# A change to a kernel

A Trainium2 kernel in raw Bass. Each change is traced through the code before it is run; then its result is given, and at the end why.

## The inputs

From the reference program:

~~~python
D_MODEL = 1024
BATCH = 1
SEQ = 512
DEPTH = 2
GRID_W = 64
CTX_LEN = 256
HEAD_DIM = 128
A_Q_HEADS = 4
A_KV_HEADS = 2
B_Q_HEADS = 4
B_KV_HEADS = 2
A_GROUP = A_Q_HEADS // A_KV_HEADS
B_GROUP = B_Q_HEADS // B_KV_HEADS
A_QW = A_Q_HEADS * HEAD_DIM
A_KVW = A_KV_HEADS * HEAD_DIM
B_QW = B_Q_HEADS * HEAD_DIM
B_KVW = B_KV_HEADS * HEAD_DIM
ATTN_SECTIONS = (A_QW, A_KVW, A_KVW, B_QW, B_KVW, B_KVW)
ATTN_IN = A_QW + 2 * A_KVW + B_QW + 2 * B_KVW
ATTN_MIX = A_QW + B_QW
ATTN_SCALE = HEAD_DIM ** -0.5
Q_BLOCK = 128
WINDOW = 128
ROPE_THETA = 10000.0
ROPE_AXIS_DIM = HEAD_DIM // 2
GLA_HEADS = 4
GLA_KEY_DIM = D_MODEL // 2
GLA_VAL_DIM = D_MODEL
GLA_DK = GLA_KEY_DIM // GLA_HEADS
GLA_DV = GLA_VAL_DIM // GLA_HEADS
GLA_IN = 2 * GLA_KEY_DIM + 2 * GLA_VAL_DIM
GLA_GATE_RANK = 16
GLA_GATE_NORM = 16.0
GLA_CHUNK = 64
D_FF = 2816
CONV_W = 3
N_ATTN_LAYERS = (DEPTH + 1) // 2
N_GLA_LAYERS = DEPTH // 2
DEEPNORM_ALPHA = (2 * DEPTH) ** 0.25
EPS = 1e-6
def setup_inputs(seed: int = 0) -> dict:
    key = jax.random.key(seed)
    ks = jax.random.split(key, 23)
    def nrm(k, shape, scale):
        return jax.random.normal(k, shape, jnp.float32) * scale
    d, f = D_MODEL, D_FF
    na, ng = N_ATTN_LAYERS, N_GLA_LAYERS
    return {
        'x': nrm(ks[0], (BATCH, SEQ, d), 1.0),
        'c': nrm(ks[1], (BATCH, d), 1.0),
        'ctx': nrm(ks[2], (BATCH, CTX_LEN, d), 1.0),
        'c_ctx': nrm(ks[3], (d,), 1.0),
        'ada_w': nrm(ks[4], (DEPTH, d, 6 * d), 0.5 * d ** -0.5),
        'ada_b': nrm(ks[5], (DEPTH, 6 * d), 0.01),
        'ln_g': 1.0 + nrm(ks[6], (DEPTH, 2, d), 0.02),
        'ln_b': nrm(ks[7], (DEPTH, 2, d), 0.02),
        'ffn_w_up': nrm(ks[8], (DEPTH, d, 2 * f), d ** -0.5),
        'ffn_conv_w': nrm(ks[9], (DEPTH, CONV_W, 2 * f), CONV_W ** -0.5),
        'ffn_conv_b': nrm(ks[10], (DEPTH, 2 * f), 0.01),
        'ffn_w_down': nrm(ks[11], (DEPTH, f, d), DEEPNORM_BETA * f ** -0.5),
        'attn_w_in': nrm(ks[12], (na, d, ATTN_IN), d ** -0.5),
        'attn_q_norm': 1.0 + nrm(ks[13], (na, HEAD_DIM), 0.02),
        'attn_k_norm': 1.0 + nrm(ks[14], (na, HEAD_DIM), 0.02),
        'attn_sink': nrm(ks[15], (na, B_Q_HEADS), 0.5),
        'attn_w_out': nrm(ks[16], (na, ATTN_MIX, d), DEEPNORM_BETA * ATTN_MIX ** -0.5),
        'gla_w_in': nrm(ks[17], (ng, d, GLA_IN), d ** -0.5),
        'gla_w_a1': nrm(ks[18], (ng, 2, d, GLA_GATE_RANK), d ** -0.5),
        'gla_w_a2': nrm(ks[19], (ng, 2, GLA_GATE_RANK, GLA_KEY_DIM), GLA_GATE_RANK ** -0.5),
        'gla_b_a': 1.0 + nrm(ks[20], (ng, 2, GLA_KEY_DIM), 0.5),
        'gla_head_norm': 1.0 + nrm(ks[21], (ng, GLA_DV), 0.02),
        'gla_w_out': nrm(ks[22], (ng, GLA_VAL_DIM, d), DEEPNORM_BETA * GLA_VAL_DIM ** -0.5),
    }
def setup_inputs(seed=0):
    import zlib
    import numpy as np
    out = dict(_drawn_inputs(seed))
    spreads = {}
    factors = {'ctx': 4.134,
     'c_ctx': 3.07,
     'ada_b': 8.0,
     'ffn_conv_b': 25.443,
     'attn_q_norm': 8.0,
     'attn_k_norm': 8.0,
     'attn_sink': 64.0,
     'gla_w_a1': 3.751,
     'gla_w_a2': 3.864,
     'gla_b_a': 3.005,
     'gla_head_norm': 46.752}
    for name, (base, spread) in spreads.items():
        noise = np.random.default_rng([zlib.crc32(name.encode()), seed]).standard_normal(out[name].shape)
        drawn = base * np.exp(spread * noise) if base else spread * noise
        out[name] = jnp.asarray(drawn.astype(out[name].dtype))
    for name, factor in factors.items():
        out[name] = (out[name] * factor).astype(out[name].dtype)
    return out
~~~

## The kernel

This version passes the check below. Parts that the changes do not touch are left out, as marked.

~~~python
from contextlib import ExitStack, nullcontext
import concourse.bass as bass
from concourse import mybir
FP32 = mybir.dt.float32
FP32R = mybir.dt.float32r
ALU = mybir.AluOpType
ACT = mybir.ActivationFunctionType
AX = mybir.AxisListType
P = 128
D_MODEL = 1024
KT = D_MODEL // P
LAT = 512
CTX = 256
TOK = LAT + CTX
# ... lines 15 to 23 left out
GLA_HEADS = 4
GLA_RANK = 16
GLA_CHUNK = 128
GLA_LEVELS = 7
# ... lines 28 to 36 left out
S_FFN0 = S_ATTN_OUT + KT
N_FFN = 2 * FT + KT * len(FF_GROUPS)
# ... lines 39 to 46 stand in the diff
ADA_TILES = 48
SH1, SC1, G1, SH2, SC2, G2 = range(0, ADA_TILES, KT)
PAIR_AFTER = (3, 4, 6, 7, 9, 10, 12, 13, 14)
FIRST_PAIRS = [(first + 2 * m) // 2 for m in range(KT // 2) for first in (SH1, SC1)]
# ... lines 51 to 59 left out
class Order:
    def __init__(self, engine, sem):
        self.engine, self.sem, self.n, self.extra = engine, sem, 0, 0
# ... lines 63 to 66 left out
    def wait(self, value=None):
        self.engine.wait_ge(self.sem, self.n + self.extra if value is None else value)
    def enter(self, i, per):
        self.extra, self.start, self.per = i * per, self.n, per
# ... lines 71 to 77 stand in the diff
        def place(name, shape, dtype=FP32, at=None):
            size = 4
            for n in shape:
                size *= n
            where = top[0] if at is None else at
# ... lines 83 to 86 left out
        x_at = top[0]
        x_hi = place("x_hi", [KT, TOK], FP32R)
        x_lo = place("x_lo", [KT, TOK], FP32R)
        hid_at = top[0]
        hid_hi = place("hid_hi", [KT, TOK], FP32R)
# ... lines 92 to 97 stand in the diff
        ada_w = [place(f"ada_w{j}", [2, KT * P]) for j in range(2)]
        ada_w += [nc.alloc_sbuf_tensor_at(f"ada_w{j + 2}", [P, 2, KT * P], FP32, offset=hid_at + 8 * KT * P * j)
# ... lines 100 to 109 left out
        eye = place("eye", [P])
# ... lines 111 to 116 left out
        def scratch(at, *shapes, dtype=FP32):
            got = []
            for name, shape in shapes:
                size = 4
                for n in shape:
                    size *= n
                got.append(nc.alloc_sbuf_tensor_at(name, [P, *shape], dtype, offset=at))
                at += (size + 31) // 32 * 32
            assert at <= nc.sbuf_usable_end, (shapes, at, nc.sbuf_usable_end)
            return got, at
# ... lines 127 to 148 left out
        [q_in0], q_in_end = scratch(k_out_end + GLA_LEVELS * P, ("q_in0", [LAT]))
        assert q_in_end <= cond_rep_at + 8 * KT * P
        [q_in1, o_buf], _ = scratch(gla_at, ("q_in1", [LAT]), ("o_buf", [2, LAT]))
        q_in = [q_in0, q_in1]
        sides2 = nc.alloc_sbuf_tensor_at("sides2", [P, 2, LAT], FP32, offset=raw_at + 3 * 4 * KT * P)
# ... lines 154 to 162 stand in the diff
                 "hid_ready", "act_seq", "dve_seq", "pool_seq", "out_done", "ssq_done", "squared", "normed",
                 "roped", "rope_p", "v_turned", "v_copied", "score_done", "shift_done", "exp_done",
                 "probs_done", "turned", "turn_copied", "pv_done", "pv_copied", "o_hi", "residual", "summed",
                 "stat_done", "h_ready", "mod_f", "x_hi_done", "centred", "std_done", "lin_done", "silu_done",
                 "acc_free", "hid_split", "a2_in", "level_in", "level_done", "low_done", "logit_done",
                 "abs_done", "log_done", "ld_done", "diff_done", "fade_done", "sides_done", "gram_done",
                 "level_used", "q_diff", "q_exp", "q_done", "k_diff", "k_exp", "k_done", "k_turned",
# ... lines 170 to 181 stand in the diff
                return ATTN_SCALE
            return head_r[:, u["q"], u["q0"] // P:u["q0"] // P + 1]
        def tile_of(n, tokens):
            return h_res[:, bass.ds(n, 1), 0:tokens].rearrange("p a b -> p (a b)")
# ... lines 186 to 193 left out
        BLOCK_LEVEL = 5
        SCAN = ((4, 5, 0, 1, 2), (5, 4, 3, 2, 1))
        STATE = ((3, 0, 1, 2, 3), (0, 3, 2, 1, 0))
# ... lines 197 to 200 left out
        def spread_r(a, b):
            return pm[2][:, a:b]
# ... lines 203 to 209 stand in the diff
            return pm[0][:, 512 * (n % 2):512 * (n % 2) + LAT]
        def segments(b, z, h, src=None):
            m = 1 << b
            v = (cum[:, z, h, 0:LAT] if src is None else src).rearrange("p (n t) -> p n t", t=2 * m)
# ... lines 214 to 218 left out
        def _(sp):
            sp.dma_start(vec[:, :], vec_in).then_inc(sem["vec_in"], 16)
            sp.dma_start(cond_rep[0:1, :, :], rep_in).then_inc(sem["rep_in"], 16)
            def slab_load(s, slot):
                if not (isinstance(s, int) and s < 4):
                    sp.wait_ge(sem["split_lo"], s - 3)
                sp.dma_start(raw[slot][:, :], slabs_in[s]).then_inc(raw_in[slot], 16)
            def ada_load(n, slot, taken=None):
                sp.wait_ge(sem["ada_taken"], n - 1 if taken is None else taken)
                sp.dma_start(ada_w[slot][:, :, :].rearrange("p a b -> p (a b)"), ada_in[n]).then_inc(ada_in_sem[slot], 16)
            for m in range(KT // 2):
                for j in (2 * m + 1, 2 * m):
                    sp.dma_start(ada_w[j][:, :, :].rearrange("p a b -> p (a b)"), (first_in[m] if j % 2 == 0 else ada_in[FIRST_PAIRS[j]])).then_inc(
                        ada_first[j], 16)
                    if j % 2 == 1:
                        sp.dma_start(h_res[:, 2 * m:2 * m + 2, :], x_in[:, 2 * m:2 * m + 2, :]).then_inc(x_loaded[m], 16)
# ... lines 235 to 239 left out
            sp.dma_start(rope[:, :, :], rope_in).then_inc(sem["const_in"], 16)
# ... lines 241 to 254 left out
            sp.dma_start(eye[:, :], eye_in).then_inc(sem["const_in"], 16)
            sp.dma_start(band[:, :], band_in).then_inc(sem["const_in"], 16)
# ... lines 257 to 286 left out
            for i in range(12, 17):
                for u in range(4):
                    slab_load(4 * i + u + S_FFN0, u)
                    if u % 2 == 1 and 2 * i + u // 2 + 19 < ADA_TILES:
# ... lines 291 to 307 stand in the diff
            for n in range(KT):
                sp.wait_ge(sem["h_ready"], 3 * KT + n + 1)
                sp.dma_start(out[:, n, :], h_res[:, n, 0:LAT]).then_inc(sem["out_done"], 16)
            sp.wait_ge(sem["out_done"], 16 * KT)
        @block.tensor
        def _(pe):
            def slab(base, i, u, hi, lo, tokens, tiles=KT, ready=None, value=0):
                s = base + u + i * 4
                slot, out_p = (base + u) % 2, pm[(base + u) % 2]
                pe.wait_ge(sem["split_lo"], s + 1)
                if not (isinstance(s, int) and s < 2):
                    pe.wait_ge(sem["psum_free"], s - 1)
                for k in range(tiles):
                    if ready is not None:
                        pe.wait_ge(ready, value + k + 1)
                    ks = slice(k * P, (k + 1) * P)
                    for w, x in ((w_hi, hi), (w_hi, lo), (w_lo, hi)):
                        for a, b in HALVES if tokens == TOK else HALVES[:1]:
                            last = pe.matmul(out_p[:, a:b], w[slot][:, ks], x[:, k, a:b],
                                             start=(k == 0 and w is w_hi and x is hi),
                                             stop=(k == tiles - 1 and w is w_lo))
                last.then_inc(sem["slab_done"], 1)
            def first_slabs(base, hi, lo, tokens, tiles, before=None):
                for n, (k, ready, value) in enumerate(tiles):
                    if before is not None:
                        before(n)
                    if n == 0:
                        pe.wait_ge(sem["split_lo"], base + 2)
                        if base > 0:
                            pe.wait_ge(sem["psum_free"], base)
                    pe.wait_ge(ready, value)
                    ks = slice(k * P, (k + 1) * P)
                    for slot in (base % 2, (base + 1) % 2):
# ... lines 341 to 345 left out
                        if n == KT - 1:
                            last.then_inc(sem["slab_done"], 1)
# ... lines 348 to 351 left out
            def stats(c, tokens=TOK):
                pe.wait_ge(sem["added"], KT * (c + 1))
# ... lines 354 to 365 left out
            pe.wait_ge(sem["rep_in"], 16)
# ... lines 367 to 401 left out
            pe.wait_ge(sem["psum_free"], N_ATTN_IN)
# ... lines 403 to 413 left out
                last.then_inc(sem["key_r"], 1)
# ... lines 415 to 471 left out
            def first_down(s, tokens, tiles, hidden):
# ... lines 473 to 481 left out
                pe.wait_ge(sem["split_lo"], s + 1)
                pe.wait_ge(sem["psum_free"], s - 1)
# ... lines 484 to 486 left out
                pe.wait_ge(sem["split_lo"], s + 2)
                pe.wait_ge(sem["psum_free"], s)
# ... lines 489 to 491 left out
                tile(0, tiles - 1).then_inc(sem["slab_done"], 1)
                for k in range(tiles - 3, tiles):
                    last = tile(1, k)
                last.then_inc(sem["slab_done"], 1)
# ... lines 496 to 512 left out
            def logits(j):
                z, h = j // GLA_HEADS, j % GLA_HEADS
                if j == 0:
                    pe.wait_ge(sem["low_done"], 1)
                    pe.wait_ge(sem["a2_in"], 16)
# ... lines 518 to 531 left out
            with pe.Fori(0, 2) as i:
                def turn_v(u):
                    pe.wait_ge(sem["psum_free"], S_GLA_V + u + 1 + 4 * i)
                    pe.wait_ge(sem["v_copied"], TOK // P + u - 1 + 4 * i)
                    for t in range(TOK // P):
                        last = pe.transpose(pm[2 + u % 2][:, t * P:(t + 1) * P], v_turn[:, u % 2, t * P:(t + 1) * P],
                                            eye[:, :])
                    last.then_inc(sem["v_turned"], 1)
                for u in range(4):
                    slab(S_GLA_V, i, u, x_hi, x_lo, TOK)
# ... lines 542 to 550 stand in the diff
                pe.wait_ge(sem["k_done"], q + 1)
                if q >= 1:
# ... lines 553 to 559 stand in the diff
                pe.wait_ge(sem["k_copied"], q + 1)
                if h >= 1:
# ... lines 562 to 598 left out
            def head_mean(h):
# ... lines 600 to 602 left out
                for vt in range(2):
# ... lines 604 to 612 stand in the diff
                    if h >= 1 and b in (1, 2):
                        head_output(h - 1, (2 * b - 2, 2 * b - 1))
# ... lines 615 to 628 left out
            first_slabs(S_GLA_OUT, o_hi2, o_lo2, LAT, [(k, sem["o_ready"], k + 1) for k in range(KT)],
# ... lines 630 to 636 left out
        def _(act):
            order = Order(act, sem["act_seq"])
# ... lines 639 to 651 stand in the diff
                    evacuate(s, i, u, pm[(base + u) % 2])
            act.wait_ge(sem["vec_in"], 16)
            act.activation(cond[:, :, :].rearrange("p a b -> p (a b)"), col("cond", 0, 2 * KT), ACT.Silu).then_inc(
                sem["cond_done"], 1)
            for c in range(2):
                act.wait_ge(sem["rep_spread"], c + 1)
                act.activation(cond_rep[:, c, :], pm[c][:, :], ACT.Silu).then_inc(sem["rep_done"], 1)
            for s in range(2):
                split(s, s)
            def modulate(n, first, tokens, scale, shift):
                act.wait_ge(sem["x_ready"], first + n - 3)
# ... lines 663 to 666 left out
            def high_part(n, first, tokens):
                act.wait_ge(sem["mod_f"], first + n + 1)
                act.activation(x_hi[:, n, 0:tokens], mod_t[:, n % 4, 0:tokens], ACT.Copy).then_inc(sem["x_hi_done"], 1)
# ... lines 670 to 679 left out
            def copy_qkv(s, i, u, src):
                act.activation(qkv[:, s, :], src[:, 0:TOK], ACT.Copy).then_inc(sem["psum_free"], 1)
# ... lines 682 to 688 left out
            for t in range(TOK // P):
                act.wait_ge(sem["v_turned"], t + 1)
                act.activation(v_tok[:, t, :], pm[t % 2][:, 0:4 * P], ACT.Copy).then_inc(sem["v_copied"], 1)
            def copy_turned(n):
                width = len(UNITS[n]["tiles"]) * P
                act.wait_ge(sem["turned"], n + 1)
                act.activation(probs_t[:, n % 2, 0:width], pm[n % 3][:, 0:width], ACT.Copy).then_inc(sem["turn_copied"], 1)
            def out_hi(n):
                u = UNITS[n]
                act.wait_ge(sem["pv_done"], n + 1)
                act.activation(x_hi[:, u["out"], u["q0"]:u["q0"] + P], weighed(n), ACT.Copy).then_inc(
# ... lines 700 to 722 left out
            def residual_phase(base, layer, part, tokens, norm=None):
                act.wait_ge(sem["ada_taken"], 12 if base == S_ATTN_OUT else 24 * (layer + 1))
                def evacuate(s, i, u, src):
# ... lines 726 to 733 left out
                    last.then_inc(sem["psum_free"], 1)
# ... lines 735 to 766 left out
            def ffn(base, layer, tokens):
                s0 = base
                done = FT * layer
                for g, tiles in enumerate(FF_GROUPS):
                    with act.Fori(0, tiles // 2) as i:
                        for u in range(4):
                            def evacuate(s, i, u, src):
# ... lines 774 to 782 left out
                                if u % 2 == 1:
                                    act.wait_ge(sem["psum_free"], s)
                                    act.activation(acc_g[:, 0:tokens], acc_g[:, 0:tokens], ACT.Silu).then_inc(
                                        sem["silu_done"], 1)
                                    act.wait_ge(sem["acc_free"], pair + 2)
                                    act.activation(hid_hi[:, bass.ds(2 * i + u // 2, 1), 0:tokens],
                                                   hid_f[:, 0:tokens].rearrange("p (a b) -> p a b", a=1), ACT.Copy).then_inc(sem["hid_split"], 1)
# ... lines 790 to 796 left out
            def take_low(s, i, u, src):
                act.activation(low[0:2 * GLA_RANK, :], src[0:2 * GLA_RANK, 0:TOK], ACT.Copy).then_inc(sem["psum_free"], 1)
                act.wait_ge(sem["psum_free"], s + 1)
                act.sem_inc(sem["low_done"], 1)
            def take_key(s, i, u, src):
                act.activation(gla_k[:, u - 1, :], src[:, 0:TOK], ACT.Copy).then_inc(sem["psum_free"], 1)
# ... lines 803 to 816 left out
            def take_query(s, i, u, src):
                act.activation(gla_q[:, u - 1 - GLA_HEADS, :], src[:, 0:LAT], ACT.Copy, scale=P ** -0.5).then_inc(sem["psum_free"], 1)
            step(S_GLA, 0, 0, take_low)
            for n in range(2 * GLA_HEADS):
                step(S_GLA, 0, n + 1, take_key if n < GLA_HEADS else take_query)
# ... lines 822 to 828 stand in the diff
                def copy_value(u):
                    act.wait_ge(sem["v_turned"], TOK // P + u + 1 + 4 * i)
                    act.activation(gla_v[:, :, bass.ds(4 * P * i + u * P, P)],
# ... lines 832 to 847 stand in the diff
                sem["decay_done"], 1)
            act.wait_ge(sem["decay_done"], 1)
            act.activation(chunk_sum[:, :, :, :].rearrange("p a b c -> p (a b c)"),
                           chunk_sum[:, :, :, :].rearrange("p a b c -> p (a b c)"), ACT.Copy, scale=INV).then_inc(
                sem["decay_done"], 1)
            act.wait_ge(sem["decay_done"], 2)
            act.wait_ge(sem["slab_done"], S_GLA_OUT)
# ... lines 855 to 865 left out
            def copy_keys(q):
                act.wait_ge(sem["k_turned"], q + 1)
                if q == 0:
# ... lines 869 to 876 stand in the diff
                act.activation(q_in[0][:, :], cum[:, 0, h, 0:LAT], ACT.Exp, scale=INV)
# ... lines 878 to 880 left out
                last.then_inc(sem["q_exp"], 1)
# ... lines 882 to 887 stand in the diff
                    act.wait_ge(sem["o_done"], h - 1)
                act.activation(pairs[:, h % 2, :], level_bank(n), ACT.Copy, scale=2.0).then_inc(sem["level_used"], 1)
# ... lines 890 to 895 left out
            def output_std(h):
# ... lines 897 to 899 left out
                act.activation(o_r[:, :], pm[1][:, 512:1024], ACT.Sqrt, bias=col("eps")).then_inc(sem["o_std"], 1)
            def finish_head(h):
                for vt in range(2):
                    act.wait_ge(sem["o_gated"], 2 * h + vt + 1)
                    act.activation(o_hi2[:, 2 * h + vt, :], o_buf[:, vt, :], ACT.Copy).then_inc(sem["o_hi_done"], 1)
            def level_decay(m):
                if m >= GLA_HEADS * GLA_LEVELS:
# ... lines 907 to 912 stand in the diff
                act.wait_ge(sem["level_used"], n)
                for p0 in range(0, P, m):
                    f0 = p0 ^ m
                    last = act.activation(chunks(pairs[p0:p0 + m, h % 2, :])[:, :, f0:f0 + m],
# ... lines 917 to 920 left out
            level_decay(1)
# ... lines 922 to 927 stand in the diff
                        copy_keys(2 * h)
# ... lines 929 to 933 left out
                    if b == 4:
                        copy_keys(2 * h + 1)
                        if h + 1 < GLA_HEADS:
# ... lines 937 to 947 stand in the diff
            norm_phase(2, LAT)
# ... lines 949 to 951 left out
        def _(dve):
            order = Order(dve, sem["dve_seq"])
            def rest(s, nxt, i=0):
# ... lines 955 to 965 stand in the diff
            dve.memset(mean_w[:, :], 1.0 / D_MODEL).then_inc(sem["ones_done"], 1)
# ... lines 967 to 979 left out
            def take_pair(tile, src):
                got = mods[:, :, :, :].rearrange("p l n c -> p (l n) c")[:, bass.ds(tile, 2), :]
                bias = col("ada_b", tile, 2).unsqueeze(2).to_broadcast([P, 2, 2])
                dve.tensor_tensor(got, src, bias, ALU.add).then_inc(
# ... lines 984 to 988 left out
            dve.wait_ge(sem["vec_in"], 16)
            dve.tensor_scalar(col("sink", 0, N_HEADS), col("sink", 0, N_HEADS), -1.0, None, ALU.mult).then_inc(
                sem["sink_done"], 1)
# ... lines 992 to 1001 left out
            def take_first(n):
# ... lines 1003 to 1007 left out
                dve.tensor_scalar(mods[:, 0, SC1 + n, :], ada_raw[:, m % 2, half, :], col("ada_b", SC1 + n), 1.0,
                                  ALU.add, ALU.add).then_inc(sem["ada_taken"], 1)
# ... lines 1010 to 1028 left out
                dve.wait_ge(sem["psum_free"], h + 1)
# ... lines 1030 to 1062 left out
                dve.wait_ge(sem["key_r"], h + 1)
# ... lines 1064 to 1114 left out
            def residual_phase(base, tokens, scale, norm=None, beside=None, per=0):
                first = done[0]
# ... lines 1117 to 1119 left out
                def evacuate(s, i, u, src):
                    n = 4 * i + u
                    dve.wait_ge(sem["psum_free"], s + 1)
# ... lines 1123 to 1128 left out
                            dve.wait_ge(sem["added"], KT * norm + n)
                        dve.tensor_tensor(sum1[:, 0:tokens], sum1[:, 0:tokens], tile_of(n, tokens), ALU.add).then_inc(
                            sem["added"], 1)
                if base + KT == N_SLABS or base == S_ATTN_OUT:
                    for j in range(8):
                        step(base + j, 0, 0, lambda s, i, u, src, j=j: evacuate(s, 0, j, src),
                             first=norm is not None and j == 7)
# ... lines 1136 to 1196 left out
            def ffn(base, layer, tokens):
                s0 = base
                done = FT * layer
                for g, tiles in enumerate(FF_GROUPS):
# ... lines 1201 to 1206 left out
                    with nullcontext(0) if unrolled else dve.Fori(0, tiles // 2) as i0:
                      for i in range(tiles // 2) if unrolled else (i0,):
                        if not unrolled:
                            order.enter(i, 4 + per)
                        for u in range(4):
                            def evacuate(s, i, u, src):
# ... lines 1213 to 1228 left out
                                last.then_inc(sem["psum_free"], 1)
                                if u % 2 == 1:
                                    dve.wait_ge(sem["psum_free"], s + 1)
# ... lines 1232 to 1273 left out
            step(S_GLA, 0, 0)
            for n in range(2 * GLA_HEADS):
                step(S_GLA, 0, n + 1)
# ... lines 1277 to 1288 stand in the diff
            dve.wait_ge(sem["level_in"], 16)
            dve.tensor_copy(level[:, :, :], level_f[:, :, :]).then_inc(sem["level_done"], 1)
            dve.wait_ge(sem["level_done"], 1)
            def level_diff(m):
# ... lines 1293 to 1295 left out
                if m >= 3:
                    dve.wait_ge(sem["gram_done"], LEVELS * ((m - 3) // GLA_LEVELS) + (m - 3) % GLA_LEVELS + 2)
                for z in range(2):
                    left, right, mid = segments(b, z, h)
                    to_left, _, _ = segments(b, z, h, sides(m)[:, z, :])
                    _, to_right, _ = segments(b, z, h, sides(m)[:, 1 - z, :])
# ... lines 1302 to 1312 left out
            def scan(q):
# ... lines 1314 to 1317 left out
                for j in range(5):
                    n = 5 * q + j
                    dst, src = state(z, STATE[z][j]), state_sum(j)
                    if j == 0:
                        dve.tensor_copy(dst, src).then_inc(sem["s_done"], 1)
                    else:
                        dve.wait_ge(sem["s_done"], n)
                        c = SCAN[z][j]
                        dve.scalar_tensor_tensor(dst, state(z, STATE[z][j - 1]), decay[:, z, h, c:c + 1], src,
                                                 ALU.mult, ALU.add).then_inc(sem["s_done"], 1)
            def output_rms(h):
                dve.wait_ge(sem["o_std"], h + 1)
                dve.reciprocal(o_r[:, :], o_r[:, :]).then_inc(sem["o_rms"], 1)
            def scale_output(h):
                dve.wait_ge(sem["o_rms"], h + 1)
                for vt in range(2):
                    dve.scalar_tensor_tensor(o_buf[:, vt, :], pm[3][:, 512 * vt:512 * (vt + 1)], col("head_norm", vt),
                                             o_r[:, :], ALU.mult, ALU.mult).then_inc(sem["o_scaled"], 1)
# ... lines 1336 to 1345 left out
            def fade_queries(h):
                dve.wait_ge(sem["q_exp"], h + 1)
                for z in range(2):
# ... lines 1349 to 1354 stand in the diff
                        sem["o_gated"], 1)
# ... lines 1356 to 1359 left out
            for h in range(GLA_HEADS):
                for b in range(GLA_LEVELS):
                    m = GLA_LEVELS * h + b
# ... lines 1363 to 1368 stand in the diff
                        dve.copy_predicated(chunks(pairs[:, h % 2, :]),
# ... lines 1370 to 1400 left out
        def _(pool):
            order = Order(pool, sem["pool_seq"])
            def low_part(first, tokens):
                for n in range(KT):
                    pool.wait_ge(sem["x_hi_done"], first + n + 1)
                    pool.tensor_tensor(x_lo[:, n, 0:tokens], mod_t[:, n % 4, 0:tokens], x_hi[:, n, 0:tokens].bitcast(FP32),
                                       ALU.subtract).then_inc(sem["x_ready"], 1)
            for s in range(N_ATTN_IN):
                if s < 6:
                    pool.wait_ge(sem["psum_free"], s + 1)
# ... lines 1411 to 1413 left out
            def sums_phase(c, tokens):
                order.mark(pool.memset(sum2[:, 0:tokens], 0.0))
                order.wait()
                for n in range(KT):
# ... lines 1418 to 1420 left out
                    pool.tensor_tensor(sum2[:, 0:tokens], sum2[:, 0:tokens], sq_t[:, n % 2, 0:tokens],
                                       ALU.add).then_inc(sem["summed"], 1)
# ... lines 1423 to 1432 left out
def _units():
    heads = [("b", h) for h in range(N_HEADS)] + [("a", h) for h in range(N_HEADS)]
    for group, h in heads:
        kv = h // (N_HEADS // N_KV)
        for q0 in (0, P, LAT, 2 * P, 3 * P, LAT + P):
# ... lines 1438 to 1446 left out
            spans, at = [], 0
            for a, b in keys:
                while a < b:
                    n = min(b - a, 512 - at % 512)
                    spans.append((at, a, a + n))
                    at, a = at + n, a + n
# ... lines 1453 to 1457 left out
def _slabs(attn_w_in, attn_w_out, gla_w_in, gla_w_a1, gla_w_out, ffn_w_up, ffn_w_down):
    import numpy as np
    def cut(w, n, rows=None):
        w = w[:, n * P:(n + 1) * P] if rows is None else w[rows[0] * P:rows[1] * P, n * P:(n + 1) * P]
        full = np.zeros((KT * P, P), w.dtype)
        full[:w.shape[0], :w.shape[1]] = w
        return full.reshape(KT, P, P).transpose(1, 0, 2).reshape(P, KT * P)
    def ffn(layer):
        got, first = [], 0
        for tiles in FF_GROUPS:
            for j in range(first, first + tiles):
                got += [cut(ffn_w_up[layer], j), cut(ffn_w_up[layer], FT + j)]
            got += [cut(ffn_w_down[layer], n, (first, first + tiles)) for n in range(KT)]
            first += tiles
# ... lines 1472 to 1480 stand in the diff
           attn_w_in, attn_q_norm, attn_k_norm, attn_sink, attn_w_out,
           gla_w_in, gla_w_a1, gla_w_a2, gla_b_a, gla_head_norm, gla_w_out):
    import numpy as np
# ... lines 1484 to 1490 left out
    got = run_bass_kernel_spmd(nc, [arrays], core_ids=[0]).results[0]["out"]
# ... lines 1492 to 1496 left out
def _arrays(np, x, c, ctx, c_ctx, ada_w, ada_b, ln_g, ln_b, ffn_w_up, ffn_conv_w, ffn_conv_b, ffn_w_down,
# ... lines 1498 to 1504 left out
        _columns(gla_b_a), _columns(gla_head_norm), np.full((P, 1), EPS, np.float32)], axis=1)
# ... lines 1506 to 1508 left out
    cond_rep = np.stack([c[0], c_ctx]).reshape(1, 2, D_MODEL)
# ... lines 1510 to 1515 stand in the diff
    angle = np.concatenate([(t // GRID_W).astype(np.float32)[:, None] * freq,
                            (t % GRID_W).astype(np.float32)[:, None] * freq], axis=-1).T
    rope = np.stack([np.concatenate([np.cos(angle)] * 2), np.concatenate([np.sin(angle), -np.sin(angle)])], axis=1)
    q, k = np.arange(P)[:, None], np.arange(3 * P)[None, :] - P
    band = np.where(np.abs(k - q) <= WINDOW, 0.0, MASKED)
    first, second = np.arange(P)[:, None], np.arange(P)[None, :]
    level = []
    for b in range(GLA_LEVELS):
        m = 1 << b
        pair = (first // (2 * m) == second // (2 * m)) & (first // m != second // m)
# ... lines 1526 to 1532 stand in the diff
~~~

## The check

Each version is built for the chip and then run in the instruction-level simulator with its race detector on. The run must end, and the outputs must be finite and agree with the reference within bounds. A version can fail by a data race, a semaphore race, a deadlock, NaN or inf, wrong values, a read of memory that it has not written, or a refusal by the build. The simulator fills memory that was never written with NaN and refuses most reads of bytes that still belong to an earlier tile.

## Change 1, to the kernel above

~~~diff
--- before.py
+++ after.py
@@ -39,8 +39,7 @@
 S_GLA = S_FFN0 + N_FFN
 S_GLA_Q = S_GLA + 1 + GLA_HEADS
 S_GLA_V = S_GLA_Q + GLA_HEADS
-S_GLA_G = S_GLA_V + KT
-S_GLA_OUT = S_GLA_G + KT
+S_GLA_OUT = S_GLA_V + KT
 S_FFN1 = S_GLA_OUT + KT
 S_LAST_UP = S_FFN0 + 2 * (FF_GROUPS[0] + FF_GROUPS[1]) + 2 * KT
 N_SLABS = S_FFN1 + N_FFN
@@ -71,7 +70,7 @@
     def leave(self, count):
         assert self.n - self.start == self.per, (self.n - self.start, self.per)
         self.n, self.extra = self.start + self.per * count, 0
-def trunk(nc, x_in, vec_in, rep_in, slabs_in, first_in, ada_in, rope_in, band_in, eye_in, a2_in, level_in, out):
+def trunk(nc, x_in, vec_in, rep_in, slabs_in, gates_in, first_in, ada_in, rope_in, band_in, eye_in, a2_in, level_in, out):
     ctx = ExitStack()
     with ctx:
         top = [(nc.sbuf_base + 31) // 32 * 32]
@@ -92,6 +91,7 @@
         hid_lo = place("hid_lo", [KT, TOK], FP32R)
         raw_at = top[0]
         raw = [place(f"raw{j}", [KT * P]) for j in range(4)]
+        w_at = top[0]
         w_hi = [place(f"w_hi{j}", [KT * P], FP32R) for j in range(2)]
         w_lo = [place(f"w_lo{j}", [KT * P], FP32R) for j in range(2)]
         ada_at = top[0]
@@ -154,9 +154,14 @@
         k_tok = nc.alloc_sbuf_tensor_at("k_tok", [P, 5, P], FP32, offset=raw_at)
         [level_f], _ = scratch(gla_at, ("level_f", [GLA_LEVELS, P]))
         [chunk_sum, decay], _ = scratch(sums_at, ("chunk_sum", [2, GLA_HEADS, 6]), ("decay", [2, GLA_HEADS, 6]))
-        [o_hi2, o_lo2], at = scratch(x_at, ("o_hi2", [KT, LAT]), ("o_lo2", [KT, LAT]), dtype=FP32R)
-        [pairs, sides0, sides1, o_r], _ = scratch(
-            at, ("pairs", [2, LAT]), ("sides0", [2, LAT]), ("sides1", [2, LAT]), ("o_r", [LAT]))
+        [o_hi2], at = scratch(x_at, ("o_hi2", [KT, LAT]), dtype=FP32R)
+        [pairs, o_r], at = scratch(at, ("pairs", [2, LAT]), ("o_r", [LAT]))
+        assert at <= x_at + 4 * KT * TOK
+        [sides0, sides1], at = scratch(x_at + 4 * KT * TOK, ("sides0", [2, LAT]), ("sides1", [2, LAT]))
+        [o_lo2], at = scratch(at, ("o_lo2", [KT, LAT]), dtype=FP32R)
+        assert at <= hid_at
+        x_sum = [nc.alloc_sbuf_tensor_at(f"x_sum{k}", [P, LAT], FP32, offset=w_at + 4 * KT * P * (1, 3, 0, 2)[k // 2]
+                                         + 4 * LAT * (k % 2)) for k in range(KT)]
         pm = [ctx.enter_context(nc.psum_tensor(f"pm{j}", [P, 1024], FP32)) for j in range(4)]
         names = ["split_hi", "split_lo", "slab_done", "psum_free", "ada_done", "ada_taken", "rep_in", "rep_done", "rep_spread",
                  "vec_in", "const_in", "cond_done", "ones_done", "x_ready",
@@ -170,12 +175,13 @@
                  "k_copied", "s_prod", "s_done", "decay_done", "o_done", "o_sq", "o_ssq", "o_spread",
                  "o_r_copied", "o_std", "o_rms", "o_scaled", "o_gated", "o_hi_done", "o_ready", "exp_sink",
                  "var_done", "std2", "less_mean", "mean_done", "rms_done", "spread", "r_done", "squared_h",
-                 "added", "sink_done", "key_r"]
+                 "added", "sink_done", "key_r", "x_sum", "gate_done", "gate_copied", "gate_open"]
         sem = {n: ctx.enter_context(nc.semaphore(n)) for n in names}
         raw_in = [ctx.enter_context(nc.semaphore(f"raw_in{j}")) for j in range(4)]
         ada_in_sem = [ctx.enter_context(nc.semaphore(f"ada_in{j}")) for j in range(2)]
         x_loaded = [ctx.enter_context(nc.semaphore(f"x_loaded{j}")) for j in range(KT // 2)]
         ada_first = [ctx.enter_context(nc.semaphore(f"ada_first{j}")) for j in range(8)]
+        gate_in = [ctx.enter_context(nc.semaphore(f"gate_in{j}")) for j in range(2)]
         block = ctx.enter_context(nc.Block())
         def unit_scale(u):
             if u["sink"] is not None:
@@ -203,7 +209,12 @@
         def spread_m(a, b):
             return pm[3][:, a:b]
         def state_sum(j):
-            return (pm[1][:, 256 * j:256 * (j + 1)] if j < 4 else pm[2][:, TOK:TOK + 256])
+            return (pm[1][:, 256 * j:256 * (j + 1)] if j < 4 else pm[2][:, 0:256])
+        def turned_key(j):
+            return pm[2][:, j * P:(j + 1) * P] if j < 4 else pm[1][:, 0:P]
+        gate_bank = pm[2][:, LAT:2 * LAT]
+        def gate_raw(i):
+            return raw[1 + i % 2]
         def sides(m):
             return (sides0, sides1, sides2)[m % 3]
         def level_bank(n):
@@ -291,17 +302,29 @@
                         ada_load(2 * i + u // 2 + 19, 1 - u // 2)
             sp.wait_ge(sem["ada_taken"], ADA_TILES)
             sp.dma_start(a2[0:2 * GLA_RANK, :, :], a2_in).then_inc(sem["a2_in"], 16)
-            with sp.Fori(23, 29) as i:
+            with sp.Fori(23, S_GLA_OUT // 4) as i:
                 for u in range(4):
                     slab_load(4 * i + u, u)
+            slab_load(S_GLA_OUT - 1, 0)
+            def gate_load(i):
+                if i < 2:
+                    sp.wait_ge(sem["split_lo"], S_GLA_OUT - 3 + i)
+                else:
+                    sp.wait_ge(sem["gate_done"], i - 1)
+                sp.dma_start(gate_raw(i)[:, :], gates_in[i]).then_inc(gate_in[i % 2], 16)
+            gate_load(0)
+            gate_load(1)
             sp.wait_ge(sem["v_copied"], TOK // P + 8)
             sp.dma_start(level_f[:, :, :], level_in).then_inc(sem["level_in"], 16)
-            for u in range(3):
-                slab_load(4 * 29 + u, u)
+            for i in range(2, KT):
+                gate_load(i)
+            for u in range(2):
+                sp.wait_ge(sem["gate_done"], KT - 1 + u)
+                slab_load(S_GLA_OUT + u, 1 + u)
             sp.wait_ge(sem["gram_done"], LEVELS * GLA_HEADS)
-            slab_load(4 * 29 + 3, 3)
+            slab_load(S_GLA_OUT + 2, 3)
             sp.wait_ge(sem["s_prod"], 2 * GLA_HEADS)
-            with sp.Fori(30, N_SLABS // 4) as i:
+            with sp.Fori((S_GLA_OUT + 3) // 4, N_SLABS // 4) as i:
                 for u in range(4):
                     slab_load(4 * i + u, u)
             slab_load(N_SLABS - 1, (N_SLABS - 1) % 4)
@@ -542,9 +565,6 @@
                     if u >= 1:
                         turn_v(u - 1)
                 turn_v(3)
-            with pe.Fori(0, 2) as i:
-                for u in range(4):
-                    slab(S_GLA_G, i, u, x_hi, x_lo, LAT)
             pe.wait_ge(sem["psum_free"], S_GLA_OUT)
             pe.wait_ge(sem["v_copied"], TOK // P + 8)
             def turn_keys(q):
@@ -553,7 +573,7 @@
                     pe.wait_ge(sem["k_copied"], q)
                     pe.wait_ge(sem["s_done"], 5 * q)
                 for j, c in enumerate(SCAN[q % 2]):
-                    last = pe.transpose(pm[2][:, j * P:(j + 1) * P], k_out[:, c * P:(c + 1) * P], eye[:, :])
+                    last = pe.transpose(turned_key(j), k_out[:, c * P:(c + 1) * P], eye[:, :])
                 last.then_inc(sem["k_turned"], 1)
             def chunk_states(q):
                 h = q // 2
@@ -604,9 +624,25 @@
                     last = pe.matmul(pm[1][:, 512:1024], rms_w[:, 0:1].to_broadcast([P, P]), o_buf[:, vt, :],
                                      start=(vt == 0), stop=(vt == 1))
                 last.then_inc(sem["o_ssq"], 1)
+            def gate_tiles(step_):
+                i = step_ // 3
+                if i >= KT:
+                    return
+                first = 3 * (step_ % 3)
+                if first == 0:
+                    pe.wait_ge(gate_in[i % 2], 16 * (i // 2 + 1))
+                    if i >= 1:
+                        pe.wait_ge(sem["gate_copied"], i)
+                for k in range(first, min(first + 3, KT)):
+                    pe.wait_ge(sem["x_sum"], k + 1)
+                    last = pe.matmul(gate_bank, gate_raw(i)[:, k * P:(k + 1) * P], x_sum[k][:, :],
+                                     start=(k == 0), stop=(k == KT - 1))
+                if first + 3 >= KT:
+                    last.then_inc(sem["gate_done"], 1)
             gram(0, 0)
             for h in range(GLA_HEADS):
                 for b in range(GLA_LEVELS):
+                    gate_tiles(GLA_LEVELS * h + b)
                     gram(h, b + 1)
                     if b == 0:
                         turn_keys(2 * h)
@@ -639,13 +675,13 @@
             def split(s, slot):
                 act.wait_ge(raw_in[slot % 4], 16 * (s // 4 + 1) if isinstance(s, int) else s)
                 act.activation(w_hi[slot % 2][:, :], raw[slot % 4][:, :], ACT.Copy).then_inc(sem["split_hi"], 1)
-            def step(base, i, u, evacuate, first=False):
+            def step(base, i, u, evacuate, first=False, ahead=True):
                 s = base + u + 4 * i
                 act.wait_ge(sem["slab_done"], s + 1)
                 if first:
                     evacuate(s, i, u, pm[(base + u) % 2])
                 nxt = base + u + 2
-                if not (isinstance(s, int) and s + 2 >= N_SLABS):
+                if ahead and not (isinstance(s, int) and s + 2 >= N_SLABS):
                     act.wait_ge(raw_in[nxt % 4], 16 * (nxt // 4 + 1) + 16 * i)
                     act.activation(w_hi[nxt % 2][:, :], raw[nxt % 4][:, :], ACT.Copy).then_inc(sem["split_hi"], 1)
                 if not first:
@@ -822,7 +858,7 @@
                 if n % 2 == 0:
                     softplus(n // 2)
             act.wait_ge(sem["ld_done"], 2 * GLA_HEADS)
-            with act.Fori(0, 2) as i:
+            for i in range(2):
                 def take_value(s, i, u, src):
                     act.wait_ge(sem["v_turned"], TOK // P + u - 1 + 4 * i)
                     act.activation(v_turn[:, u % 2, :], src[:, 0:TOK], ACT.Copy).then_inc(sem["psum_free"], 1)
@@ -832,16 +868,10 @@
                                    pm[2 + u % 2][:, 0:TOK].rearrange("p (a b) -> p a b", b=P), ACT.Copy).then_inc(
                         sem["v_copied"], 1)
                 for u in range(4):
-                    step(S_GLA_V, i, u, take_value)
+                    step(S_GLA_V, i, u, take_value, ahead=4 * i + u + 2 < KT)
                     if u >= 1:
                         copy_value(u - 1)
                 copy_value(3)
-            def take_gate(s, i, u, src):
-                act.activation(gla_g[:, bass.ds(4 * i + u, 1), :], src[:, 0:LAT].rearrange("p (a b) -> p a b", a=1),
-                               ACT.Silu).then_inc(sem["psum_free"], 1)
-            with act.Fori(0, 2) as i:
-                for u in range(4):
-                    step(S_GLA_G, i, u, take_gate)
             INV = 1.0 / 16.0
             act.activation(decay[:, :, :, :].rearrange("p a b c -> p (a b c)"),
                            chunk_sum[:, :, :, :].rearrange("p a b c -> p (a b c)"), ACT.Exp, scale=INV).then_inc(
@@ -869,8 +899,8 @@
                     act.wait_ge(sem["split_lo"], S_GLA_OUT)
                 else:
                     act.wait_ge(sem["s_prod"], q)
-                act.activation(k_tok[:, :, :], pm[2][:, 0:5 * P].rearrange("p (a b) -> p a b", b=P), ACT.Copy).then_inc(
-                    sem["k_copied"], 1)
+                act.activation(k_tok[:, 0:4, :], pm[2][:, 0:4 * P].rearrange("p (a b) -> p a b", b=P), ACT.Copy)
+                act.activation(k_tok[:, 4, :], turned_key(4), ACT.Copy).then_inc(sem["k_copied"], 1)
             def query_decay(h):
                 if h >= 1:
                     act.wait_ge(sem["o_done"], h)
@@ -882,6 +912,8 @@
             def diagonal(h):
                 n = LEVELS * h
                 act.wait_ge(sem["gram_done"], n + 1)
+                if h == 0:
+                    act.wait_ge(sem["x_sum"], KT)
                 if h >= 1:
                     act.wait_ge(sem["level_used"], n)
                 if h >= 2:
@@ -907,6 +939,15 @@
                     return
                 act.wait_ge(sem["diff_done"], m + 1)
                 act.activation(sides(m)[:, :, :], sides(m)[:, :, :], ACT.Exp, scale=INV).then_inc(sem["fade_done"], 1)
+            def copy_gate(step_):
+                i = step_ // 3 - 1
+                if step_ % 3 == 0 and 0 <= i < KT:
+                    act.wait_ge(sem["gate_done"], i + 1)
+                    act.activation(gla_g[:, i, :], gate_bank, ACT.Copy).then_inc(sem["gate_copied"], 1)
+            def open_gate(h):
+                act.wait_ge(sem["gate_copied"], 2 * h + 2)
+                act.activation(gla_g[:, 2 * h:2 * h + 2, :], gla_g[:, 2 * h:2 * h + 2, :], ACT.Silu).then_inc(
+                    sem["gate_open"], 1)
             def block_copy(h, b):
                 n, m = LEVELS * h + b + 1, 1 << b
                 act.wait_ge(sem["gram_done"], n + 1)
@@ -922,6 +963,7 @@
             for h in range(GLA_HEADS):
                 for b in range(GLA_LEVELS):
                     level_decay(GLA_LEVELS * h + b + 2)
+                    copy_gate(GLA_LEVELS * h + b)
                     if b == 0:
                         diagonal(h)
                     if b == 1:
@@ -937,11 +979,17 @@
                             key_decay(2 * h + 2)
                     if h >= 1 and b == 5:
                         output_std(h - 1)
+                        open_gate(h - 1)
+                    if h == GLA_HEADS - 1 and b == 4:
+                        for s in range(S_GLA_OUT, S_GLA_OUT + 2):
+                            act.wait_ge(sem["gate_done"], KT)
+                            split(s, s)
                     if b >= BLOCK_LEVEL:
                         block_copy(h, b)
                     if h >= 1 and b == 6:
                         finish_head(h - 1)
             square_output(GLA_HEADS - 1)
+            open_gate(GLA_HEADS - 1)
             output_std(GLA_HEADS - 1)
             finish_head(GLA_HEADS - 1)
             residual_phase(S_GLA_OUT, 1, G1, LAT, norm=2)
@@ -955,11 +1003,11 @@
                 dve.wait_ge(sem["split_hi"], s + 1)
                 dve.tensor_tensor(w_lo[nxt % 2][:, :], raw[nxt % 4][:, :], w_hi[nxt % 2][:, :].bitcast(FP32),
                                   ALU.subtract).then_inc(sem["split_lo"], 1)
-            def step(base, i, u, evacuate=None, first=False):
+            def step(base, i, u, evacuate=None, first=False, ahead=True):
                 s = base + u + 4 * i
                 if first:
                     evacuate(s, i, u, pm[(base + u) % 2])
-                if not (isinstance(s, int) and s + 2 >= N_SLABS):
+                if ahead and not (isinstance(s, int) and s + 2 >= N_SLABS):
                     rest(s + 2, base + u + 2)
                 if evacuate is not None and not first:
                     evacuate(s, i, u, pm[(base + u) % 2])
@@ -1277,12 +1325,17 @@
                 if n % 2 == 0:
                     decays(n)
                     decays(n + 1)
-            with dve.Fori(0, 2) as i:
-                for u in range(4):
-                    step(S_GLA_V, i, u)
-            with dve.Fori(0, 2) as i:
-                for u in range(4):
-                    step(S_GLA_G, i, u)
+            for n in range(KT - 2):
+                step(S_GLA_V, n // 4, n % 4)
+            def join(k):
+                dve.tensor_tensor(x_sum[k][:, :], x_hi[:, k, 0:LAT].bitcast(FP32), x_lo[:, k, 0:LAT].bitcast(FP32),
+                                  ALU.add).then_inc(sem["x_sum"], 1)
+            dve.wait_ge(sem["slab_done"], S_GLA_OUT - 1)
+            for k in range(KT // 2):
+                join(k)
+            dve.wait_ge(sem["slab_done"], S_GLA_OUT)
+            for k in range(KT // 2, KT):
+                join(k)
             dve.wait_ge(sem["psum_free"], S_GLA_OUT)
             dve.wait_ge(sem["v_copied"], TOK // P + 8)
             dve.wait_ge(sem["decay_done"], 2)
@@ -1349,6 +1402,7 @@
                     last = dve.tensor_tensor(q_in[z][:, :], q_in[z][:, :], gla_q[:, h, :], ALU.mult)
                 last.then_inc(sem["q_done"], 1)
             def gate_output(h):
+                dve.wait_ge(sem["gate_open"], h + 1)
                 for vt in range(2):
                     dve.wait_ge(sem["o_scaled"], 2 * h + vt + 1)
                     dve.tensor_tensor(o_buf[:, vt, :], o_buf[:, vt, :], gla_g[:, 2 * h + vt, :], ALU.mult).then_inc(
@@ -1363,6 +1417,8 @@
                     level_diff(m + 2)
                     level_sides(m + 1)
                     n = LEVELS * h + b + 1
+                    if h == GLA_HEADS - 1 and b >= BLOCK_LEVEL:
+                        rest(S_GLA_OUT + b - BLOCK_LEVEL, S_GLA_OUT + b - BLOCK_LEVEL)
                     if b < BLOCK_LEVEL:
                         dve.wait_ge(sem["gram_done"], n + 1)
                         dve.wait_ge(sem["level_used"], n)
@@ -1472,9 +1528,9 @@
         return got
     got = [cut(attn_w_in[0], n) for n in ATTN_COLS] + [cut(attn_w_out[0], n) for n in range(KT)] + ffn(0)
     rank = np.concatenate([gla_w_a1[0, 0], gla_w_a1[0, 1]], axis=1)
-    got += [cut(rank, 0)] + [cut(gla_w_in[0], n) for n in (*range(4, 8), *range(0, 4), *range(8, 24))]
+    got += [cut(rank, 0)] + [cut(gla_w_in[0], n) for n in (*range(4, 8), *range(0, 4), *range(8, 16))]
     got += [cut(gla_w_out[0], n) for n in range(KT)] + ffn(1)
-    return np.stack(got)
+    return np.stack(got), np.stack([cut(gla_w_in[0], n) for n in range(16, 24)])
 def _columns(a):
     return a.reshape(-1, P).T
 def kernel(x, c, ctx, c_ctx, ada_w, ada_b, ln_g, ln_b, ffn_w_up, ffn_conv_w, ffn_conv_b, ffn_w_down,
@@ -1510,6 +1566,7 @@
     a2 = np.zeros((2 * GLA_RANK, 2, GLA_HEADS * P), np.float32)
     for z in range(2):
         a2[z * GLA_RANK:(z + 1) * GLA_RANK, z] = gla_w_a2[0, z]
+    slabs, gates = _slabs(attn_w_in, attn_w_out, gla_w_in, gla_w_a1, gla_w_out, ffn_w_up, ffn_w_down)
     t = np.arange(LAT)
     freq = np.power(np.float32(ROPE_THETA), -np.arange(HEAD_DIM // 4, dtype=np.float32) * 2.0 / (HEAD_DIM // 2))
     freq = freq.astype(np.float32)
@@ -1526,7 +1583,7 @@
         level.append(pair)
     out = {
         "x": tokens.T.reshape(KT, P, TOK).transpose(1, 0, 2), "vec": vec, "cond_rep": cond_rep,
-        "slabs": _slabs(attn_w_in, attn_w_out, gla_w_in, gla_w_a1, gla_w_out, ffn_w_up, ffn_w_down),
+        "slabs": slabs, "gates": gates,
         "first_ada": first_ada, "ada": ada, "rope": rope, "band": band, "eye": np.eye(P), "a2": a2,
         "level": np.stack(level, axis=1)}
     return {n: np.ascontiguousarray(a, dtype=np.float32) for n, a in out.items()}
~~~

### Trace

1. The hunks, in order.
- Slab constants: `S_GLA_G` goes, `S_GLA_OUT = S_GLA_V + KT`.
- `trunk` gains `gates_in`; `w_at` marks w_hi0.
- Scratch: `o_hi2`, `pairs`, `o_r` go in x_hi; `sides0`, `sides1`, `o_lo2` in x_lo; `x_sum` overlays w_hi/w_lo.
- Semaphores: `x_sum`, `gate_done`, `gate_copied`, `gate_open`, and two `gate_in`.
- PSUM: `state_sum(4)` goes to pm2 0:256, `turned_key(4)` to pm1 0:128, `gate_bank` is pm2 512:1024.
- SP: gate loads into raw1/raw2, shifted slab loads.
- PE: gate slabs become `gate_tiles` in the head loop.
- ACT: `ahead` flag, unrolled V loop, split `copy_keys`, `copy_gate`, `open_gate`, late splits.
- DVE: unrolled V, `join`, gate wait, late `rest`.
- Host: slab list split into slabs and gates.

2. Slab numbers. FT = 22 and three FF groups make N_FFN = 44 + 24 = 68. The literal 23 in the old `Fori(23, 29)` fits S_GLA = 92 (24 + 68). Then S_GLA_V = 101 and S_GLA_OUT falls from 117 to 109, keeping odd parity. N_SLABS = 185. `Fori(23, 27)` loads 92..107, then 108 goes to slot 0, 109 to 1, 110 to 2, 111 to 3, `Fori(28, 46)` loads 112..183, and 184 goes to slot 0. No index is lost or repeated, and every slot is s % 4.

3. Raw buffers. Does `gate_load(0)` overwrite an unsplit slab? raw1 last holds 105, and the wait is split_lo >= 106. For gate 1, raw2 holds 106 and the wait is 107. Gate 2 waits `gate_done` >= 1 and gate 7 waits 6, so the matmuls of the slot's previous gate are finished. Slab 109 into raw1 waits gate_done 7 (gate 6 consumed); 110 into raw2 waits 8. raw_in[1] has 27 loads by slab 105, and the 28th matches 16*(109//4+1). `gate_in[0]` for gate 2 needs 32; its DMA is issued only after gate 0's 16 was consumed, so increments of two loads cannot mix.

4. k_tok is in raw0, where slab 108 sits. `copy_keys(0)` waits split_lo >= 109, which covers both reads of 108. Slab 112 waits for s_prod 8. raw3 carries sides2 after 107, and slab 111 waits for all grams.

5. Scratch bytes. x_hi is 8*768*4 = 24576: o_hi2 16384 + pairs 4096 + o_r 2048 = 22528, which fits. x_lo: sides 8192 + o_lo2 16384 = 24576, exactly reaching `hid_at`; the assert is `<=`, and all sizes are multiples of 32.

6. x_sum overlay. k 0,1 go to w_hi1, 2,3 to w_lo1, 4,5 to w_hi0, 6,7 to w_lo0. `join` 0..3 waits slab_done 108, meaning 107 (slot 1) is read. `join` 4..7 waits 109, meaning 108 (slot 0) is read. Could ACT refill slot 1 with 109 in between? `ahead=4*i+u+2 < KT` is false for n = 6, 7, and n = 5 splits 108, so no. DVE runs `rest` for n = 0..5, also ending at 108. Its slots with i = 1 use base+u+2, equal modulo 4 and 2 to s+2.

7. Are x_hi and x_lo still being read when reused? `diagonal(0)` waits x_sum KT before writing pairs; that count follows slab_done 109 as well. The first sides0/sides1 writers are DVE's `level_diff`. DVE is strict FIFO, and the join reads are followed by the `level` copy and its `level_done` wait before them. PE's x_lo reads are covered by slab_done 109.

8. Operand legality. `join` adds FP32 bitcasts into FP32, all starting at partition 0. The gate matmul takes FP32 [128,128] and [128,512] into 512 fp32 columns, one bank. The sum of high and low parts restores the modulated input to about fp32 accuracy. Gate columns 16..23 follow q 0..3, k 4..7, v 8..15.

9. PSUM. The gate accumulation remains open over three steps, with start only at k = 0. The Trainium skill's PSUM page says a first matmul clears the whole 2 KiB bank's bits, so another start in pm2's second bank would spoil it. The old users there were turned key 4 (512:640) and state sum 4 (768:1024); both moved. Grams go to pm0 through `level_bank`, the head mean to pm1, head output to pm3. `turn_v` spans that bank but PE waits v_copied 14 first.

10. pm1 bank 0 for the fifth key. For q = 0, psum_free 109 means slab output is evacuated. For q >= 1, `turn_keys` waits k_copied q and s_done 5q, so the scan has read state_sum(0) and state_sum(4). Chunk states overwrite the key columns after k_copied; that increment sits on the second copy, and the Trainium skill makes ACT a strict FIFO, so the first copy precedes it. Only part of `chunk_states` is printed, though `pe.wait_ge(sem["k_copied"], q + 1)` heads it.

11. Gate schedule. Gate i runs in steps 3i..3i+2, and `copy_gate` takes gate i at step 3i+3: gate 0 at 3, gate 3 at 12, gate 7 at 24, below 28. PE's step 21 waits gate_copied 7; ACT at step 21 waits gate_done 7, made at step 20. Is there a ring? ACT reaches that copy after `level_decay(23)`, needing diff_done 24; DVE's `level_diff(23)` needs gram_done 8*2 + 6 + 2 = 24, which is gram(2,7) at PE step 20. At step 3: level_diff(5) needs gram_done 4, issued at step 2. The printed waits form no ring. The placement of `scan`, `chunk_states` and `turn_keys(2h+1)` is partly left out.

12. `open_gate`: h-1 = 0 at step 12 needs two copied, made at 3 and 6; h-1 = 2 at step 26 needs six, the sixth at 18. The last needs eight, at 24. ACT's wait on its own copies covers the in-place Silu. DVE's `gate_output` waits gate_open; it already needed `o_std`, and `open_gate` directly follows `output_std`, so no new ring arises.

13. Late splits. At (3,4) ACT waits gate_done 8, reached at step 23, so x_sum is dead, then splits 109 and 110. Their loads wait gate_done 7 and 8, never ACT. DVE's `rest(109)` and `rest(110)` at b = 5, 6 wait split_hi 110, 111, and PE's first output slabs wait split_lo 111. ACT's (3,4) includes `copy_keys(7)`, which needs s_done 35 from scan(6). A scan(6) placed after DVE's `rest` at b = 5 would ring, but its place is unprinted.

14. Removed waits. `take_gate` took eight psum_free increments and eight slabs together, so all thresholds shift alike. SP's `level_f` load now follows gate loads 0 and 1, which need only splits; gates 2..7 come after it, so grams do not starve.

15. Weighing. No fault follows from a printed line. The riskiest new access is x_sum over the weight buffers, closed by slab_done 108/109 on entry and `act.wait_ge(sem["gate_done"], KT)` on exit. The remaining risk is a hang through unprinted placements. A pass is forecast.

Verdict before the run: it passes the check (chance of passing: 77 in 100).

### Result

The version passed the check.

## Why change 1 passed

A near version failed with a semaphore race:

~~~text
SemaphoreRace: PE (I-5111) waits for semaphore $194 gate_in >= 16, which can be met by SP (I-416) (incremented it to 16) and also by SP (I-418) (incremented it to 32): on hardware the wait may pass after either.
~~~

From that version to this one:

~~~diff
--- before.py
+++ after.py
@@ -176,5 +176,5 @@
                  "o_r_copied", "o_std", "o_rms", "o_scaled", "o_gated", "o_hi_done", "o_ready", "exp_sink",
                  "var_done", "std2", "less_mean", "mean_done", "rms_done", "spread", "r_done", "squared_h",
-                 "added", "sink_done", "key_r", "gate_in", "x_sum", "gate_done", "gate_copied", "gate_open"]
+                 "added", "sink_done", "key_r", "x_sum", "gate_done", "gate_copied", "gate_open"]
         sem = {n: ctx.enter_context(nc.semaphore(n)) for n in names}
         raw_in = [ctx.enter_context(nc.semaphore(f"raw_in{j}")) for j in range(4)]
@@ -182,4 +182,5 @@
         x_loaded = [ctx.enter_context(nc.semaphore(f"x_loaded{j}")) for j in range(KT // 2)]
         ada_first = [ctx.enter_context(nc.semaphore(f"ada_first{j}")) for j in range(8)]
+        gate_in = [ctx.enter_context(nc.semaphore(f"gate_in{j}")) for j in range(2)]
         block = ctx.enter_context(nc.Block())
         def unit_scale(u):
@@ -311,5 +312,5 @@
                 else:
                     sp.wait_ge(sem["gate_done"], i - 1)
-                sp.dma_start(gate_raw(i)[:, :], gates_in[i]).then_inc(sem["gate_in"], 16)
+                sp.dma_start(gate_raw(i)[:, :], gates_in[i]).then_inc(gate_in[i % 2], 16)
             gate_load(0)
             gate_load(1)
@@ -630,5 +631,5 @@
                 first = 3 * (step_ % 3)
                 if first == 0:
-                    pe.wait_ge(sem["gate_in"], 16 * (i + 1))
+                    pe.wait_ge(gate_in[i % 2], 16 * (i // 2 + 1))
                     if i >= 1:
                         pe.wait_ge(sem["gate_copied"], i)
~~~

The riskiest place was the completion count of the gate loads. SP issues `gate_load(0)` and `gate_load(1)` with only a `split_lo` wait between them, so two DMAs can be in flight at once. In the near version both incremented `sem["gate_in"]`, while PE waited `16 * (i + 1)`, 16 for gate 0. The message says that wait could be met by I-416 or I-418, likely the loads of gates 0 and 1. PE could then multiply from raw1 before its load had landed.

The deciding rule is on the Trainium skill's DMA page: engines finish independently, each posting part of the 16, so a wait that counts only one of two in-flight DMAs needs a semaphore that the other does not increment. The message agrees.

In this version `.then_inc(gate_in[i % 2], 16)` gives each raw slot its own count, and PE waits `16 * (i // 2 + 1)`. Gate i >= 2 is issued after `sp.wait_ge(sem["gate_done"], i - 1)`, so gate i - 2 has been waited for and consumed. One semaphore therefore never has two loads outstanding: gate 2 brings `gate_in[0]` from 16 to 32 only after PE passed 16. The chip was not run.

The trace in hindsight. The forecast was right. Step 3 decided it: "increments of two loads cannot mix" is what the near version lacked, though step 15 ranked `x_sum` as riskier.

Step 12's "`open_gate` directly follows `output_std`" is false for the last head: `open_gate(GLA_HEADS - 1)` precedes `output_std(GLA_HEADS - 1)`. It is harmless, as eight copies exist by step 24.

Step 13's "never ACT" is false through PE: gate 7 waits `gate_copied` 7, which ACT makes at step 21, before its splits at step 25. So no ring arises.

Steps 2 and 11 inferred `FF_GROUPS` and `LEVELS`; steps 10, 11 and 13 rested on left-out placements. The pass settles the doubt about a ring through scan(6), in the simulator.

To carry over. When a change streams DMA loads through alternating buffers, check that each load that a wait on its semaphore does not count is ordered after that wait, or after the completion of the loads that the wait counts; otherwise give it its own semaphore.
